# Third feed-forward down projection: low weight halves built by accumulating DMAs, with their completion signalling split by weight slot

A Trainium2 kernel in raw Bass, reviewed for correctness before it was run.

## The reference

~~~python
import math
import jax, jax.numpy as jnp
from jax import lax
import numpy as np
D_MODEL = 1024
BATCH = 1
SEQ = 512
DEPTH = 1
D_MIX = D_MODEL
HGRN_W = D_MIX // 2
CONV_W = D_MIX - HGRN_W
HGRN_HEADS = 4
HGRN_DV = HGRN_W // HGRN_HEADS
HGRN_DK = 128
HGRN_F = HGRN_HEADS * HGRN_DK
CONV_GROUPS = 8
CONV_K = 3
CHUNK = 64
MEM_LEN = 256
MEM_HEADS = 4
MEM_HD = D_MODEL // MEM_HEADS
D_FF = int(math.ceil(8 * D_MODEL / 3 / 256) * 256)
EPS = 1e-6
IN_COLS = 3 * HGRN_F // HGRN_F * 0 + HGRN_F + HGRN_F + HGRN_W + HGRN_W + 3 * CONV_W
def rms_norm(x, g):
    xf = x.astype(jnp.float32)
    y = xf * lax.rsqrt(jnp.mean(xf * xf, axis=-1, keepdims=True) + EPS)
    return (y * g.astype(jnp.float32)).astype(x.dtype)
def swiglu(h, w_gate, w_up, w_down):
    return (jax.nn.silu(h @ w_gate) * (h @ w_up)) @ w_down
def hgrn2_chunkwise(q, k, v, logf):
    b_, s_, h_, dk = q.shape
    dv = v.shape[-1]
    n = s_ // CHUNK
    def to_chunks(t):
        return t.astype(jnp.float32).reshape(b_, n, CHUNK, h_, t.shape[-1]).transpose(1, 0, 3, 2, 4)
    qc, kc, vc, lc = to_chunks(q), to_chunks(k), to_chunks(v), to_chunks(logf)
    bc = jnp.cumsum(lc, axis=-2)
    causal = jnp.tril(jnp.ones((CHUNK, CHUNK), dtype=bool))[None, None, :, :, None]
    def step(state, inp):
        qi, ki, vi, bi = inp
        diff = bi[:, :, :, None, :] - bi[:, :, None, :, :]
        decay = jnp.exp(jnp.where(causal, diff, -jnp.inf))
        scores = jnp.einsum('bhtk,bhsk,bhtsk->bhts', qi, ki, decay)
        o = jnp.einsum('bhts,bhsv->bhtv', scores, vi) + \
            jnp.einsum('bhtk,bhkv->bhtv', qi * jnp.exp(bi), state)
        b_last = bi[:, :, -1:, :]
        new_state = jnp.exp(b_last[:, :, 0, :])[..., None] * state + \
            jnp.einsum('bhsk,bhsv->bhkv', ki * jnp.exp(b_last - bi), vi)
        return new_state, o
    s0 = jnp.zeros((b_, h_, dk, dv), jnp.float32)
    _, o = lax.scan(step, s0, (qc, kc, vc, bc))
    return o.transpose(1, 0, 3, 2, 4).reshape(b_, s_, h_, dv)
def causal_depthwise_conv(u, w):
    s_ = u.shape[1]
    up = jnp.pad(u, ((0, 0), (CONV_K - 1, 0), (0, 0)))
    return sum(w[:, j] * up[:, j:j + s_, :] for j in range(CONV_K))
def first_inputs(seed: int = 0) -> dict:
    key = jax.random.key(seed)
    ks = jax.random.split(key, 24)
    L = DEPTH
    def w(k, shape, fan_in):
        return jax.random.normal(k, shape, jnp.float32) * fan_in ** -0.5
    def gain(k, shape):
        return 1.0 + 0.02 * jax.random.normal(k, shape, jnp.float32)
    return {
        "x": jax.random.normal(ks[0], (BATCH, SEQ, D_MODEL), jnp.float32),
        "mem": jax.random.normal(ks[1], (BATCH, MEM_LEN, D_MODEL), jnp.float32),
        "ffn1_norm": gain(ks[2], (L, D_MODEL)),
        "ffn1_gate": w(ks[3], (L, D_MODEL, D_FF), D_MODEL),
        "ffn1_up": w(ks[4], (L, D_MODEL, D_FF), D_MODEL),
        "ffn1_down": w(ks[5], (L, D_FF, D_MODEL), D_FF),
        "mix_norm": gain(ks[6], (L, D_MODEL)),
        "w_in": w(ks[7], (L, D_MODEL, IN_COLS), D_MODEL),
        "lb_param": 0.1 * jax.random.normal(ks[8], (L + 1, HGRN_F), jnp.float32),
        "hgrn_out_norm": gain(ks[9], (L, HGRN_W)),
        "conv_w": w(ks[10], (L, CONV_W, CONV_K), CONV_K),
        "w_out": w(ks[11], (L, D_MIX, D_MODEL), D_MIX),
        "xattn_norm": gain(ks[12], (L, D_MODEL)),
        "mem_norm": gain(ks[13], (L, D_MODEL)),
        "w_q_mem": w(ks[14], (L, D_MODEL, D_MODEL), D_MODEL),
        "w_kv_mem": w(ks[15], (L, D_MODEL, 2 * D_MODEL), D_MODEL),
        "w_o_mem": w(ks[16], (L, D_MODEL, D_MODEL), D_MODEL),
        "ffn2_norm": gain(ks[17], (L, D_MODEL)),
        "ffn2_gate": w(ks[18], (L, D_MODEL, D_FF), D_MODEL),
        "ffn2_up": w(ks[19], (L, D_MODEL, D_FF), D_MODEL),
        "ffn2_down": w(ks[20], (L, D_FF, D_MODEL), D_FF),
        "final_norm": gain(ks[21], (D_MODEL,)),
    }
def first_block(x, mem, ffn1_norm, ffn1_gate, ffn1_up, ffn1_down, mix_norm, w_in,
              lb_param, hgrn_out_norm, conv_w, w_out, xattn_norm, mem_norm,
              w_q_mem, w_kv_mem, w_o_mem, ffn2_norm, ffn2_gate, ffn2_up,
              ffn2_down, final_norm):
    b_, s_, _ = x.shape
    lb_all = jnp.cumsum(jax.nn.softmax(lb_param.astype(jnp.float32), axis=0), axis=0)
    for l in range(DEPTH):
        x = x + 0.5 * swiglu(rms_norm(x, ffn1_norm[l]), ffn1_gate[l], ffn1_up[l], ffn1_down[l])
        h = rms_norm(x, mix_norm[l])
        z = h @ w_in[l]
        o1 = HGRN_F; o2 = o1 + HGRN_F; o3 = o2 + HGRN_W; o4 = o3 + HGRN_W
        o5 = o4 + CONV_W; o6 = o5 + CONV_W
        zq, zf, zi, zg = z[..., :o1], z[..., o1:o2], z[..., o2:o3], z[..., o3:o4]
        zb, zc, zu = z[..., o4:o5], z[..., o5:o6], z[..., o6:]
        lb = lb_all[l]
        f = lb + (1.0 - lb) * jax.nn.sigmoid(zf.astype(jnp.float32))
        logf = jnp.log(f)
        kk = 1.0 - f
        q = jax.nn.silu(zq.astype(jnp.float32)) * HGRN_DK ** -0.5
        shp_k = (b_, s_, HGRN_HEADS, HGRN_DK)
        o_h = hgrn2_chunkwise(q.reshape(shp_k), kk.reshape(shp_k),
                              zi.reshape(b_, s_, HGRN_HEADS, HGRN_DV), logf.reshape(shp_k))
        g_h = hgrn_out_norm[l].astype(jnp.float32).reshape(HGRN_HEADS, HGRN_DV)
        o_h = o_h * lax.rsqrt(jnp.mean(o_h * o_h, axis=-1, keepdims=True) + EPS) * g_h
        y_hgrn = (o_h.reshape(b_, s_, HGRN_W) * jax.nn.silu(zg.astype(jnp.float32))).astype(x.dtype)
        y_conv = zb * causal_depthwise_conv(zc * zu, conv_w[l])
        x = x + jnp.concatenate([y_hgrn, y_conv.astype(x.dtype)], axis=-1) @ w_out[l]
        hq = rms_norm(x, xattn_norm[l])
        mn = rms_norm(mem, mem_norm[l])
        qm = (hq @ w_q_mem[l]).reshape(b_, s_, MEM_HEADS, MEM_HD)
        kv = mn @ w_kv_mem[l]
        km = kv[..., :D_MODEL].reshape(b_, MEM_LEN, MEM_HEADS, MEM_HD)
        vm = kv[..., D_MODEL:].reshape(b_, MEM_LEN, MEM_HEADS, MEM_HD)
        sc = jnp.einsum('bshd,bmhd->bhsm', qm.astype(jnp.float32), km.astype(jnp.float32)) * MEM_HD ** -0.5
        p = jax.nn.softmax(sc, axis=-1)
        att = jnp.einsum('bhsm,bmhd->bshd', p, vm.astype(jnp.float32)).astype(x.dtype)
        x = x + att.reshape(b_, s_, D_MODEL) @ w_o_mem[l]
        x = x + 0.5 * swiglu(rms_norm(x, ffn2_norm[l]), ffn2_gate[l], ffn2_up[l], ffn2_down[l])
    return rms_norm(x, final_norm)
MOBA_HEADS = 8
MOBA_HEAD_DIM = 64
MOBA_BLOCK = 256
MOBA_TOPK = 3
MOBA_Q_CHUNK = 16
MOBA_WIDTH = MOBA_HEADS * MOBA_HEAD_DIM
DIFF_HEADS = 4
DIFF_HEAD_DIM = 64
DIFF_Q_BLOCK = 128
DIFF_WIDTH = DIFF_HEADS * 2 * DIFF_HEAD_DIM
N_BRANCHES = 2
IN_COLS_2 = 3 * MOBA_WIDTH + 3 * DIFF_WIDTH + N_BRANCHES * D_MODEL
D_FF_2 = -(-8 * D_MODEL // (3 * 256)) * 256
NORM_EPS = 1e-6
SUBLN_EPS = 1e-5
ALIBI_MAX_BIAS = 8.0
NEG = -1e30
def rms_norm_2(x, g, eps=NORM_EPS):
    x32 = x.astype(jnp.float32)
    y = x32 * lax.rsqrt(jnp.mean(x32 * x32, axis=-1, keepdims=True) + eps)
    return (y * g.astype(jnp.float32)).astype(x.dtype)
def alibi_slopes():
    n = MOBA_HEADS + DIFF_HEADS
    slopes = 2.0 ** (-ALIBI_MAX_BIAS * np.arange(1, n + 1) / n)
    stride = n // DIFF_HEADS
    diff_idx = np.arange(DIFF_HEADS) * stride + (stride - 1)
    moba_idx = np.setdiff1d(np.arange(n), diff_idx)
    return (jnp.asarray(slopes[moba_idx], dtype=jnp.float32),
            jnp.asarray(slopes[diff_idx], dtype=jnp.float32))
def moba_attention(q, k, v, slopes):
    B, H, S, Dh = q.shape
    BS = MOBA_BLOCK
    nb = -(-S // BS)
    s_pad = nb * BS
    scale = Dh ** -0.5
    pad = ((0, 0), (0, 0), (0, s_pad - S), (0, 0))
    k_pad = jnp.pad(k, pad)
    v_pad = jnp.pad(v, pad)
    k_blocks = k_pad.reshape(B, H, nb, BS, Dh)
    v_blocks = v_pad.reshape(B, H, nb, BS, Dh)
    k_mean = jnp.mean(k_blocks.astype(jnp.float32), axis=3).astype(q.dtype)
    pos = jnp.arange(S)
    q_blk = pos // BS
    gate = jnp.einsum('bhtd,bhnd->bhtn', q, k_mean).astype(jnp.float32)
    is_past = jnp.arange(nb)[None, :] < q_blk[:, None]
    gate = jnp.where(is_past, gate, NEG)
    n_sel = max(1, min(MOBA_TOPK, nb - 1))
    _, sel = lax.top_k(gate, n_sel)
    sel_valid = jnp.arange(n_sel)[None, :] < q_blk[:, None]
    b_ix = jnp.arange(B)[:, None, None, None]
    h_ix = jnp.arange(H)[None, :, None, None]
    C = MOBA_Q_CHUNK
    sl = slopes[None, :, None, None, None]
    def chunk(c):
        t0 = c * C
        qc = lax.dynamic_slice_in_dim(q, t0, C, axis=2)
        sc = lax.dynamic_slice_in_dim(sel, t0, C, axis=2)
        vc = lax.dynamic_slice_in_dim(sel_valid, t0, C, axis=0)
        tq = t0 + jnp.arange(C)
        kg = k_blocks[b_ix, h_ix, sc]
        s_pos = sc[..., None] * BS + jnp.arange(BS)
        lp = jnp.einsum('bhcd,bhcnkd->bhcnk', qc, kg).astype(jnp.float32) * scale
        lp = lp - sl * (tq[:, None, None] - s_pos).astype(jnp.float32)
        lp = jnp.where(vc[:, :, None], lp, NEG).reshape(B, H, C, n_sel * BS)
        own0 = (t0 // BS) * BS
        ko = lax.dynamic_slice_in_dim(k_pad, own0, BS, axis=2)
        vo = lax.dynamic_slice_in_dim(v_pad, own0, BS, axis=2)
        so = own0 + jnp.arange(BS)
        dist_o = (tq[:, None] - so[None, :]).astype(jnp.float32)
        lo = jnp.einsum('bhcd,bhkd->bhck', qc, ko).astype(jnp.float32) * scale
        lo = lo - slopes[None, :, None, None] * dist_o
        lo = jnp.where(so[None, :] <= tq[:, None], lo, NEG)
        p = jax.nn.softmax(jnp.concatenate([lp, lo], axis=-1), axis=-1).astype(v.dtype)
        pp = p[..., :n_sel * BS].reshape(B, H, C, n_sel, BS)
        po = p[..., n_sel * BS:]
        vg = v_blocks[b_ix, h_ix, sc]
        return (jnp.einsum('bhcnk,bhcnkd->bhcd', pp, vg)
                + jnp.einsum('bhck,bhkd->bhcd', po, vo))
    outs = lax.map(chunk, jnp.arange(S // C))
    return outs.transpose(1, 2, 0, 3, 4).reshape(B, H, S, Dh)
def diff_attention(q1, q2, k1, k2, v, lam, slopes):
    B, H, S, d = q1.shape
    scale = d ** -0.5
    QB = DIFF_Q_BLOCK
    kpos = jnp.arange(S)
    def block(c):
        t0 = c * QB
        tq = t0 + jnp.arange(QB)
        bias = -slopes[:, None, None] * (tq[:, None] - kpos[None, :]).astype(jnp.float32)
        causal = kpos[None, :] <= tq[:, None]
        def probs(q, k):
            qc = lax.dynamic_slice_in_dim(q, t0, QB, axis=2)
            logits = jnp.einsum('bhqd,bhkd->bhqk', qc, k).astype(jnp.float32) * scale + bias[None]
            return jax.nn.softmax(jnp.where(causal, logits, NEG), axis=-1)
        a = probs(q1, k1) - lam * probs(q2, k2)
        return jnp.einsum('bhqk,bhke->bhqe', a.astype(v.dtype), v)
    outs = lax.map(block, jnp.arange(S // QB))
    return outs.transpose(1, 2, 0, 3, 4).reshape(B, H, S, 2 * d)
def second_inputs(seed: int = 0) -> dict:
    key = jax.random.key(seed)
    ks = jax.random.split(key, 17)
    L, D = DEPTH, D_MODEL
    def normal(k, shape, scale):
        return jax.random.normal(k, shape, dtype=jnp.float32) * scale
    def gain(k, n):
        return 1.0 + normal(k, (L, n), 0.05)
    return {
        'x': normal(ks[0], (BATCH, SEQ, D), 1.0),
        'norm_mix_pre_g': gain(ks[1], D),
        'w_in': normal(ks[2], (L, D, IN_COLS_2), D ** -0.5),
        'w_branch_a': normal(ks[3], (L, MOBA_WIDTH, D), MOBA_WIDTH ** -0.5),
        'w_branch_b': normal(ks[4], (L, DIFF_WIDTH, D), DIFF_WIDTH ** -0.5),
        'lam_q1': normal(ks[5], (L, DIFF_HEAD_DIM), 0.1),
        'lam_k1': normal(ks[6], (L, DIFF_HEAD_DIM), 0.1),
        'lam_q2': normal(ks[7], (L, DIFF_HEAD_DIM), 0.1),
        'lam_k2': normal(ks[8], (L, DIFF_HEAD_DIM), 0.1),
        'diff_subln_g': gain(ks[9], 2 * DIFF_HEAD_DIM),
        'w_out': normal(ks[10], (L, D, D), D ** -0.5),
        'norm_mix_post_g': gain(ks[11], D),
        'norm_ffn_pre_g': gain(ks[12], D),
        'w_gate': normal(ks[13], (L, D, D_FF_2), D ** -0.5),
        'w_up': normal(ks[14], (L, D, D_FF_2), D ** -0.5),
        'w_down': normal(ks[15], (L, D_FF_2, D), D_FF_2 ** -0.5),
        'norm_ffn_post_g': gain(ks[16], D),
    }
def second_block(x, norm_mix_pre_g, w_in, w_branch_a, w_branch_b, lam_q1, lam_k1, lam_q2, lam_k2,
              diff_subln_g, w_out, norm_mix_post_g, norm_ffn_pre_g, w_gate, w_up, w_down,
              norm_ffn_post_g):
    B, S, D = x.shape
    moba_slopes, diff_slopes = alibi_slopes()
    sizes = [MOBA_WIDTH] * 3 + [DIFF_WIDTH] * 3 + [D_MODEL] * N_BRANCHES
    split_at = [int(v) for v in np.cumsum(sizes)[:-1]]
    for l in range(DEPTH):
        lam_init = 0.8 - 0.6 * math.exp(-0.3 * l)
        h = rms_norm_2(x, norm_mix_pre_g[l])
        proj = h @ w_in[l]
        mq, mk, mv, dq, dk, dv, ga, gb = jnp.split(proj, split_at, axis=-1)
        def moba_heads(t):
            return t.reshape(B, S, MOBA_HEADS, MOBA_HEAD_DIM).transpose(0, 2, 1, 3)
        ya = moba_attention(moba_heads(mq), moba_heads(mk), moba_heads(mv), moba_slopes)
        ya = ya.transpose(0, 2, 1, 3).reshape(B, S, MOBA_WIDTH)
        dq = dq.reshape(B, S, DIFF_HEADS, 2, DIFF_HEAD_DIM).transpose(0, 2, 3, 1, 4)
        dk = dk.reshape(B, S, DIFF_HEADS, 2, DIFF_HEAD_DIM).transpose(0, 2, 3, 1, 4)
        dv = dv.reshape(B, S, DIFF_HEADS, 2 * DIFF_HEAD_DIM).transpose(0, 2, 1, 3)
        lam = (jnp.exp(jnp.sum(lam_q1[l].astype(jnp.float32) * lam_k1[l].astype(jnp.float32)))
               - jnp.exp(jnp.sum(lam_q2[l].astype(jnp.float32) * lam_k2[l].astype(jnp.float32)))
               + lam_init)
        yb = diff_attention(dq[:, :, 0], dq[:, :, 1], dk[:, :, 0], dk[:, :, 1], dv, lam, diff_slopes)
        yb = rms_norm_2(yb, diff_subln_g[l], SUBLN_EPS) * (1.0 - lam_init)
        yb = yb.transpose(0, 2, 1, 3).reshape(B, S, DIFF_WIDTH)
        merged = (jax.nn.sigmoid(ga) * (ya @ w_branch_a[l])
                  + jax.nn.sigmoid(gb) * (yb @ w_branch_b[l]))
        x = x + rms_norm_2(merged @ w_out[l], norm_mix_post_g[l])
        h = rms_norm_2(x, norm_ffn_pre_g[l])
        f = (jax.nn.silu(h @ w_gate[l]) * (h @ w_up[l])) @ w_down[l]
        x = x + rms_norm_2(f, norm_ffn_post_g[l])
    return x
def setup_inputs(seed=0):
    out = dict(first_inputs(seed))
    for name, value in second_inputs(seed + 1).items():
        if name != "x":
            out[name + "_2"] = value
    return out
def reference(
    x, mem, ffn1_norm, ffn1_gate, ffn1_up, ffn1_down, mix_norm, w_in, lb_param, hgrn_out_norm,
    conv_w, w_out, xattn_norm, mem_norm, w_q_mem, w_kv_mem, w_o_mem, ffn2_norm, ffn2_gate,
    ffn2_up, ffn2_down, final_norm, norm_mix_pre_g_2, w_in_2, w_branch_a_2, w_branch_b_2,
    lam_q1_2, lam_k1_2, lam_q2_2, lam_k2_2, diff_subln_g_2, w_out_2, norm_mix_post_g_2,
    norm_ffn_pre_g_2, w_gate_2, w_up_2, w_down_2, norm_ffn_post_g_2,
):
    x = first_block(
        x, mem, ffn1_norm, ffn1_gate, ffn1_up, ffn1_down, mix_norm, w_in, lb_param,
        hgrn_out_norm, conv_w, w_out, xattn_norm, mem_norm, w_q_mem, w_kv_mem, w_o_mem,
        ffn2_norm, ffn2_gate, ffn2_up, ffn2_down, final_norm,
    )
    return second_block(
        x, norm_mix_pre_g_2, w_in_2, w_branch_a_2, w_branch_b_2, lam_q1_2, lam_k1_2, lam_q2_2,
        lam_k2_2, diff_subln_g_2, w_out_2, norm_mix_post_g_2, norm_ffn_pre_g_2, w_gate_2,
        w_up_2, w_down_2, norm_ffn_post_g_2,
    )
_drawn_inputs = setup_inputs
def setup_inputs(seed=0):
    import zlib
    import numpy as np
    out = dict(_drawn_inputs(seed))
    spreads = {}
    factors = {'ffn1_norm': 3.141,
     'lb_param': 8.0,
     'hgrn_out_norm': 5.346,
     'xattn_norm': 8.0,
     'mem_norm': 8.0,
     'ffn2_norm': 5.593,
     'lam_q1_2': 4.186,
     'lam_k1_2': 3.546}
    for name, (base, spread) in spreads.items():
        noise = np.random.default_rng([zlib.crc32(name.encode()), seed]).standard_normal(out[name].shape)
        drawn = base * np.exp(spread * noise) if base else spread * noise
        out[name] = __import__('jax').numpy.asarray(drawn.astype(out[name].dtype))
    for name, factor in factors.items():
        out[name] = (out[name] * factor).astype(out[name].dtype)
    return out
~~~

## The kernel before

This version failed with a semaphore race:

~~~text
SemaphoreRace: Pool (I-1041) increments semaphore 105:w_added from 16 to 32 and is not ordered after DVE (I-11183)'s wait for it >= 16, which can be met by Pool (I-1039) (incremented it to 16) and also by this update: on hardware the wait may pass after either.
~~~

Parts that the change does not touch are left out, as marked.

~~~python
import math
from contextlib import ExitStack
import concourse.bass as bass
from concourse import mybir
F32 = mybir.dt.float32
F32R = mybir.dt.float32r
I32 = mybir.dt.int32
ACT = mybir.ActivationFunctionType
ALU = mybir.AluOpType
AX_X = mybir.AxisListType.X
P = 128
T = 512
D = 1024
C = D // P
TT = T // P
MEM = 256
FF = 2816
FC = FF // P
HEADS = 4
EPS = 1e-6
EPS_SUBLN = 1e-5
LAM_INIT = 0.8 - 0.6 * math.exp(0.0)
MASKED = 1e33
SLOPES = [2.0 ** (-8.0 * n / 12) for n in range(1, 13)]
DIFF_SLOPES = SLOPES[2::3]
MOBA_SLOPES = [s for n, s in enumerate(SLOPES) if n % 3 != 2]
LEVELS = 9
W = 2048
GAIN_ROWS = [("ffn1_norm", 8), ("mix_norm", 8), ("xattn_norm", 8), ("mem_norm", 8), ("ffn2_norm", 8),
             ("final_norm", 8), ("norm_mix_pre_g_2", 8), ("norm_mix_post_g_2", 8), ("norm_ffn_pre_g_2", 8),
             ("hgrn_out_norm", 4), ("diff_subln_g_2", 1), ("lb_param", 8)]
GAIN_AT = {}
for _name, _rows in GAIN_ROWS:
    GAIN_AT[_name] = sum(r for n, r in GAIN_ROWS[:len(GAIN_AT)])
GAINS = sum(r for _, r in GAIN_ROWS)
GATE_UNITS, DOWN_UNITS = FC, FC // 2
FFN_UNITS = GATE_UNITS + DOWN_UNITS
MIX1_UNITS, SQUARE_UNITS, MIX2_UNITS, BRANCH_UNITS = 14, 4, 20, 4
ATT_ORDER = (("q", 0), ("q", 1), ("v", 0), ("v", 1), ("q", 2), ("q", 3), ("v", 2), ("v", 3))
ATT_UNITS = len(ATT_ORDER)
ATT_BANK = (0, 2, 0, 0, 2, 0, 2, 2)
U_FFN1 = 0
U_MIX1 = U_FFN1 + FFN_UNITS
U_K = U_MIX1 + MIX1_UNITS
U_OUT1 = U_K + SQUARE_UNITS
U_ATT = U_OUT1 + SQUARE_UNITS
U_O = U_ATT + ATT_UNITS
U_FFN2 = U_O + SQUARE_UNITS
U_MIX2 = U_FFN2 + FFN_UNITS
U_BRANCH = U_MIX2 + MIX2_UNITS
U_OUT2 = U_BRANCH + BRANCH_UNITS
U_FFN3 = U_OUT2 + SQUARE_UNITS
UNITS = U_FFN3 + FFN_UNITS
ZQ, ZF, ZI, ZG, ZB, ZC, ZU = range(0, 3584, 512)
# ... lines 55 to 60 left out
STREAMS = [(0 if g == S_FFN1 else 2 if g == S_FINAL else 1) for g in range(7)]
SUMS_BEFORE = [sum(STREAMS[:g]) for g in range(7)]
R_FFN1, R_MIX1, R_ATT, R_FFN2, R_FINAL, R_MIX2, R_POST2, R_POST2B, R_FFN3 = range(9)
HALF = (slice(0, T // 2), slice(T // 2, T))
# ... lines 65 to 80 left out
TILE_AT = {3: 0, 2: 512, 0: 896, 1: 1024}
KEYS_AT = {0: 0, 1: 512, 3: 896, 2: 1024}
MAPS = 16
X_BANK = (4, 5, 6, 7, 2, 3, 4, 5)
def two_blocks(nc, a, out):
    with ExitStack() as ctx:
        def sem(name):
            return ctx.enter_context(nc.semaphore(name))
# ... lines 89 to 123 left out
        KB = 1024
# ... lines 125 to 137 left out
        cv = at("conv_out", [P, HEADS, T], F32, arena + 40 * KB)
        cu = at("conv_in", [P, HEADS, T + 2], F32, arena + 48 * KB)
        mnhi = at("mem_hi", [P, C, MEM], F32R, arena + 57 * KB)
        mnlo = at("mem_lo", [P, C, MEM], F32R, arena + 65 * KB)
        hsuf = at("hgrn_suffix", [P, T], F32, arena + 73 * KB)
        qk = [at(f"hgrn_qk{s}", [P, T], F32, arena + (75 + 2 * s) * KB) for s in range(2)]
        pt = at("hgrn_scores", [P, TT * 640], F32, arena + 79 * KB)
        s32 = at("hgrn_diag", [P, TT, 32], F32, arena + 89 * KB)
        osb = at("hgrn_o", [P, T], F32, arena + 89 * KB + 512)
        osq = at("hgrn_o_sq", [P, T], F32, arena + 91 * KB + 512)
        orstd = at("hgrn_o_rstd", [P, T], F32, arena + 93 * KB + 512)
        mem_tok = at("mem_tok", [P, 2, D], F32, arena + 79 * KB)
        memt = at("mem_t", [P, C, MEM], F32, arena + 48 * KB)
        memsq = at("mem_sq", [P, C, MEM], F32, arena + 40 * KB)
        kmh = at("mem_k_hi", [P, C, MEM], F32R, arena + 16 * KB)
        kml = at("mem_k_lo", [P, C, MEM], F32R, arena + 48 * KB)
        vmh = at("mem_v_hi", [P, 2, D], F32R, arena + 8 * KB)
        vml = at("mem_v_lo", [P, 2, D], F32R, arena)
        qx = at("att_q", [P, C, T], F32, arena + 24 * KB)
        px = at("att_p", [P, TT, MEM], F32, arena + 40 * KB)
        qxl = at("att_q_lo", [P, C, T], F32R, arena + 24 * KB)
        qxh = at("att_q_hi", [P, C, T], F32R, arena + 73 * KB)
        pth = at("att_pt_hi", [P, 2, T], F32R, arena + 44 * KB)
        ptl = at("att_pt_lo", [P, 2, T], F32R, arena + 89 * KB)
        ga = at("gate_a", [P, C, T], F32, arena)
        mq = at("moba_q", [P, HEADS, T], F32, arena + 16 * KB)
        dq = at("diff_q", [P, HEADS, T], F32, arena + 24 * KB)
        dk = at("diff_k", [P, HEADS, T], F32, arena + 32 * KB)
        dv = at("diff_v", [P, TT, T], F32, arena + 40 * KB)
        mk = at("moba_k", [P, HEADS, T], F32, arena + 48 * KB)
        kdh = at("map_kk_hi", [P, T], F32R, arena + 92 * KB)
        qst = at("map_q_hi_lo", [P, T], F32R, arena + 94 * KB)
        mv = at("moba_v", [P, TT, T], F32, arena + 56 * KB)
        gb = at("gate_b", [P, C, T], F32, arena + 48 * KB)
        mhi = at("merged_hi", [P, C, T], F32R, arena + 16 * KB)
        mlo = at("merged_lo", [P, C, T], F32R, arena + 32 * KB)
        pm = [at(f"map_p{s}", [P, 1280], F32, arena + (64 + 5 * s) * KB) for s in range(2)]
        ptm = at("map_pt", [P, 1280], F32, arena + 74 * KB)
        dist = at("distance", [P, T], F32, arena + 79 * KB)
        bias = [at(f"alibi{s}", [P, T], F32, arena + (81 + 2 * s) * KB) for s in range(2)]
        ysq = at("diff_y_sq", [P, T], F32, arena + 85 * KB)
        lastsq = at("last_squares", [P, C, T], F32, arena + 64 * KB)
        yrstd = at("diff_y_rstd", [P, T], F32, arena + 87 * KB)
        stat = at("map_stats", [P, 2, 4, 4], F32, arena + 89 * KB)
        lamv = at("lam_vectors", [P, 4, 64], F32, arena + 90 * KB)
        lams = at("lam_tmp", [P, 64], F32, arena + 91 * KB)
        assert arena_size >= 96 * KB
        def gain(name, c):
            return gains[:, GAIN_AT[name] + c:GAIN_AT[name] + c + 1]
        LB, LBE, OMLB, SUBG = 0, 24, 8, 12
        NLAM, LSUM, LEXP = 13, 16, 18
        SS, RT3 = 32, 44
        GG, RTOK, PG, XSQ = 48, 56, 64, 72
        bank = [ctx.enter_context(nc.psum_tensor(f"bank{b}", [P, 512], F32)) for b in range(8)]
        w_loaded = [sem("w_loaded0"), sem("w_loaded1")]
        w_hi_ready, w_lo_ready = sem("w_hi_ready"), sem("w_lo_ready")
        w_neg, w_added = sem("w_neg"), sem("w_added")
        unit_done = sem("unit_done")
        x_loaded = [[sem(f"x_loaded{half}_{i}") for i in range(TT)] for half in range(2)]
        first_loaded = [[sem(f"first_loaded{half}_{g}") for g in range(2)] for half in range(2)]
        first_hi, first_lo = sem("first_hi"), sem("first_lo")
        first_sq, first_diag = sem("first_sq"), sem("first_diag")
        gain1_loaded, gains_loaded, taps_loaded = sem("gain1_loaded"), sem("gains_loaded"), sem("taps_loaded")
        gain1_t, gain1_ready = sem("gain1_t"), sem("gain1_ready")
        mem_loaded, lam_loaded, stored = sem("mem_loaded"), sem("lam_loaded"), sem("stored")
        ident_steps, dist_steps = sem("ident_steps"), sem("dist_steps")
        gains_t, gains_ready, small_steps, lb_exp = sem("gains_t"), sem("gains_ready"), sem("small_steps"), sem("lb_exp")
        mask_iota, mask_steps = sem("mask_iota"), sem("mask_steps")
        x_turned, x_ready = sem("x_turned"), sem("x_ready")
        sq_ready, sq_added, sq_summed = sem("sq_ready"), sem("sq_added"), sem("sq_summed")
        ln_done, rstd_ready, final_steps = sem("ln_done"), sem("rstd_ready"), sem("final_steps")
        rstd_turned, rtok_ready = sem("rstd_turned"), sem("rtok_ready")
        n_hi_ready, n_ready, n_used = sem("n_hi_ready"), sem("n_ready"), sem("n_used")
        scaled, half_done = sem("scaled"), sem("half_done")
        gu_scaled, silu_ready, h_product = sem("gu_scaled"), sem("silu_ready"), sem("h_product")
        h_hi_ready, h_ready, down_done = sem("h_hi_ready"), sem("h_ready"), sem("down_done")
        m1_act, m1_dve, m1_fn = sem("m1_act"), sem("m1_dve"), sem("m1_fn")
        q_scaled, f_steps, logf_ready = sem("q_scaled"), sem("f_steps"), sem("logf_ready")
        conv_pad, conv_steps = sem("conv_pad"), sem("conv_steps")
        mem_turned, memt_ready, memsq_ready, mem_summed = sem("mem_turned"), sem("memt_ready"), sem("memsq_ready"), sem("mem_summed")
        mem_rstd, mem_scaled, mem_hi_ready, mem_ready = sem("mem_rstd"), sem("mem_scaled"), sem("mem_hi_ready"), sem("mem_ready")
        sums_ready, decay_ready, qk_ready, qk_used = sem("sums_ready"), sem("decay_ready"), sem("qk_ready"), sem("qk_used")
        diag_done = sem("diag_done")
        s32_steps, scores_dve, scores_act = sem("s32_steps"), sem("scores_dve"), sem("scores_act")
        o_done, o_copied, o_summed, o_rstd, y_steps = sem("o_done"), sem("o_copied"), sem("o_summed"), sem("o_rstd"), sem("y_steps")
        y1_hi, y1_ready, pt_zero = sem("y1_hi"), sem("y1_ready"), sem("pt_zero")
        qx_ready, sx_done, mx_ready, px_ready, px_norm = sem("qx_ready"), sem("sx_done"), sem("mx_ready"), sem("px_ready"), sem("px_norm")
        px_inv = sem("px_inv")
        tx_done, ptx_ready, ax_done, ax_read, ax_hi, ax_ready = sem("tx_done"), sem("ptx_ready"), sem("ax_done"), sem("ax_read"), sem("ax_hi"), sem("ax_ready")
        qx_scaled, qx_hi, km_hi, km_ready = sem("qx_scaled"), sem("qx_hi"), sem("km_hi"), sem("km_ready")
        vm_hi, vm_ready, ptx_hi = sem("vm_hi"), sem("vm_ready"), sem("ptx_hi")
        pair_loaded = [sem("pair_loaded0"), sem("pair_loaded1")]
        pair_hi, pair_ready = sem("pair_hi"), sem("pair_ready")
        v_done = sem("v_done")
        m2_act, m2_dve, m2_tanh = sem("m2_act"), sem("m2_dve"), sem("m2_tanh")
        lam_steps, lam_exp, bias_ready = sem("lam_steps"), sem("lam_exp"), sem("bias_ready")
        map_scores, map_max, map_neg, map_exp = sem("map_scores"), sem("map_max"), sem("map_neg"), sem("map_exp")
        map_inv, map_norm, map_turned, map_pt = sem("map_inv"), sem("map_norm"), sem("map_turned"), sem("map_pt")
        av_done, yb_sq, yb_summed, yb_rstd, y2_steps = sem("av_done"), sem("yb_sq"), sem("yb_summed"), sem("yb_rstd"), sem("y2_steps")
        ya_copied, yb_copied, y2_hi, y2_ready = sem("ya_copied"), sem("yb_copied"), sem("y2_hi"), sem("y2_ready")
        br_done, br_a, br_b, br_sum, br_hi, br_ready = sem("br_done"), sem("br_a"), sem("br_b"), sem("br_sum"), sem("br_hi"), sem("br_ready")
        ypost_ready, out_ready = sem("ypost_ready"), sem("out_ready")
        xt_turned, xt_ready, post_loaded = sem("xt_turned"), sem("xt_ready"), sem("post_loaded")
        y3_sq, y3_sum, y3_root, y3_scaled = sem("y3_sq"), sem("y3_sum"), sem("y3_root"), sem("y3_scaled")
        block = ctx.enter_context(nc.Block())
        def k_major(w):
            return w.rearrange("(k p) n -> p k n", p=P)
        def pairs(t, L, which):
            return t.rearrange("p (n two l) -> p n two l", two=2, l=L)[:, :, which, :]
        def m1_emptied(v):
            if v < 4:
                return m1_dve, 2 * v + 2
            if v < 6:
# ... lines 251 to 258 left out
        VALUES_BEFORE = {"mix1": 0, "att0": 3, "att1": 4, "moba": 5, "diff": 8}
# ... lines 260 to 378 left out
        def _(pool):
# ... lines 380 to 384 left out
            pool.iota(maskt[:, 1, :], [[1, 32]], base=0, channel_multiplier=0).then_inc(mask_iota, 1)
            def add_squares(g, chunks=range(1, C)):
                for c in chunks:
                    n = add_count(g, c)
                    pool.wait_ge(sq_ready, square_count(g, c))
                    if n > 1:
                        pool.wait_ge(sq_added, n - 1)
                    pool.tensor_tensor(sumsq[:, :], sumsq[:, :], sq[n % 2][:, :], ALU.add).then_inc(sq_added, 1)
            def hgrn_sums(h):
                pre, suf = hf[:, h, :], hsuf[:, :]
                if h:
                    pool.wait_ge(decay_ready, 2 * LEVELS * h)
                pool.memset(suf, 0.0).then_inc(sums_ready, 1)
                pool.wait_ge(logf_ready, h + 1)
                for l in range(LEVELS - 1):
                    L = 1 << l
                    n = T // (2 * L)
                    whole_odd = pairs(pre, L, 1)[:, :, L - 1:L].to_broadcast([P, n, L])
                    whole_even = pairs(pre, L, 0)[:, :, L - 1:L].to_broadcast([P, n, L])
                    pool.wait_ge(decay_ready, 2 * (LEVELS * h + l) + 2)
                    pool.wait_ge(sums_ready, 17 * h + 1 + 2 * l)
                    pool.tensor_tensor(pairs(suf, L, 0), pairs(suf, L, 0), whole_odd, ALU.add).then_inc(sums_ready, 1)
                    pool.wait_ge(sums_ready, 17 * h + 2 + 2 * l)
                    pool.tensor_tensor(pairs(pre, L, 1), pairs(pre, L, 1), whole_even, ALU.add).then_inc(sums_ready, 1)
            for i in range(TT):
                pool.wait_ge(first_sq, i + 1)
                pool.tensor_scalar(sumsq[:, i * P:(i + 1) * P], ident[:, :], small[:, XSQ + i:XSQ + i + 1], None,
                                   ALU.mult).then_inc(first_diag, 1)
            add_squares(S_MIX1)
            for n in range(3):
                pool.wait_ge(memsq_ready, n + 1)
                half = 4 >> n
                pool.tensor_tensor(memsq[:, 0:half, :], memsq[:, 0:half, :], memsq[:, half:2 * half, :],
                                   ALU.add).then_inc(memsq_ready, 1)
            pool.wait_ge(mem_turned, 4)
            pool.memset(pt[:, :], 0.0).then_inc(pt_zero, 1)
            for h in range(HEADS):
                hgrn_sums(h)
            for g in (S_ATT, S_FFN2, S_FINAL):
                add_squares(g)
            pool.wait_ge(unit_done, U_MIX2)
            pool.iota(dist[:, :], [[-1, T]], base=T - P, channel_multiplier=1,
                      allow_small_or_imprecise_dtypes=True).then_inc(dist_steps, 1)
            pool.wait_ge(dist_steps, 1)
            pool.affine_select(dist[:, :], dist[:, :], [[-1, T]], ALU.is_ge, MASKED, base=T - P,
                               channel_multiplier=1).then_inc(dist_steps, 1)
            pool.wait_ge(dist_steps, 2)
            for m in range(MAPS):
                if m >= 2:
                    pool.wait_ge(map_max, 4 * (m - 1))
                slope = MOBA_SLOPES[m] if m < 8 else DIFF_SLOPES[(m - 8) // 2]
                pool.tensor_scalar(bias[m % 2][:, :], dist[:, :], -slope, None, ALU.mult).then_inc(bias_ready, 1)
            down3 = a["w_down_2"][0].rearrange("(k p) n -> p k n", p=P)
            for n in range(2, DOWN_UNITS - 1):
                pool.wait_ge(w_neg, n - 1)
                pool.dma_start(wlo[(U_FFN3 + GATE_UNITS + n) % 2][:, :].rearrange("p (k n) -> p k n", k=2),
                               down3[:, 2 * n:2 * n + 2, :], accum_op=ALU.add).then_inc(w_added, 16)
        @block.tensor
        def _(pe):
            def products(acc, w_hi, w_lo, x_hi, x_lo, start, stop):
                pe.matmul(acc, w_hi, x_hi, start=start, stop=False)
                pe.matmul(acc, w_hi, x_lo, start=False, stop=False)
                return pe.matmul(acc, w_lo, x_hi, start=False, stop=stop)
            def unit_split(u):
                pe.wait_ge(w_lo_ready, u + 1)
            def dense_released(u, pair, xh, xl):
                unit_split(u)
                s = u % 2
                for m in range(2):
                    for k in range(C):
                        w0 = k * 256 + m * P
                        mm = products(bank[pair + m][:, :], whi[s][:, w0:w0 + P], wlo[s][:, w0:w0 + P],
                                      xh[:, k, :], xl[:, k, :], k == 0, k == C - 1)
                        if k == C - 1 or m:
                            mm.then_inc(unit_done if m and k == C - 1 else n_used, 1)
            def dense(u, pair, xh, xl, wait_x=None, width=T, hooks=None, order=range(C), released=0):
                unit_split(u)
                s = u % 2
                for n, k in enumerate(order):
                    if wait_x is not None:
                        wait_x(k)
                    for m in range(2):
                        w0 = k * 256 + m * P
                        mm = products(bank[pair + m][:, 0:width], whi[s][:, w0:w0 + P], wlo[s][:, w0:w0 + P],
                                      xh[:, k, :], xl[:, k, :], n == 0, n == C - 1)
                    if n == C - 1:
                        mm.then_inc(unit_done, 1)
                    elif n < released:
                        mm.then_inc(n_used, 1)
                    if hooks and n in hooks:
                        hooks[n]()
            def dense_half(u, first_bank, half, xh, xl, hooks=None):
                unit_split(u)
                s = u % 2
                for m in range(2):
                    for k in range(C):
                        w0 = k * 256 + m * P
                        mm = products(bank[first_bank + m][:, HALF[0]], whi[s][:, w0:w0 + P], wlo[s][:, w0:w0 + P],
                                      xh[:, k, HALF[half]], xl[:, k, HALF[half]], k == 0, k == C - 1)
                        if k == C - 1:
                            mm.then_inc(unit_done if m and half else half_done, 1)
                        if hooks and C * m + k in hooks:
                            hooks[C * m + k]()
            def dense_values(u, part, first_bank, xh, xl, tiles, hooks=None, free=None):
                unit_split(u)
                s = u % 2
                for i in range(tiles):
                    if free is not None and i == 2:
                        pe.wait_ge(*free)
                    acc, t0 = bank[first_bank + i][:, :], slice(i * P, i * P + P)
                    for kk in range(4):
                        k, w0 = 4 * part + kk, slice(kk * 512, kk * 512 + 512)
                        begin, end = part == 0 and kk == 0, part == 1 and kk == 3
# ... lines 498 to 972 left out
        def _(act):
# ... lines 974 to 1019 left out
            def ffn_steps(f, base):
# ... lines 1021 to 1045 left out
                if f == 2:
                    for n in range(DOWN_UNITS - 3):
                        split_unit(b + n)
                        act.wait_ge(w_hi_ready, b + n + 1)
                        act.activation(wlo[(b + n) % 2][:, :], whi[(b + n) % 2][:, :].bitcast(F32), ACT.Copy, scale=-1.0).then_inc(w_neg, 1)
                else:
                    with act.Fori(0, (DOWN_UNITS - 3) // 2) as i:
# ... lines 1053 to 1482 left out
        def _(dve):
# ... lines 1484 to 1495 left out
            def add_down(f, base, use, gain_at):
                for c in range(C):
                    if c < C - 1:
                        dve.wait_ge(down_done, (C - 1) * f + c + 1)
                    else:
                        dve.wait_ge(unit_done, base + FFN_UNITS)
                    dve.scalar_tensor_tensor(x[:, c, :], bank[c][:, :], 0.5, x[:, c, :], ALU.mult, ALU.add).then_inc(x_ready, 1)
                    if c:
                        lo(use, gain_at, c - 1)
                lo(use, gain_at, C - 1)
            def add_square(base, stage, use, name):
                for j in range(SQUARE_UNITS):
                    if j < 3:
                        split_unit(base + j + 2)
                    for c in (2 * j, 2 * j + 1):
                        if c == C - 2:
                            dve.wait_ge(n_used, C * stage + 1)
                        else:
                            dve.wait_ge(unit_done, base + j + 1)
                        dve.tensor_tensor(x[:, c, :], bank[c % 4][:, :], x[:, c, :], ALU.add).then_inc(x_ready, 1)
                        if c == C - 2:
                            for done in range(C - 2):
                                lo(use, named(name), done)
                for c in (C - 2, C - 1):
                    lo(use, named(name), c)
            def ffn_steps(f, base, root):
                h0 = FC * f
                def gate_up(par, half, j, jj, first):
                    if not isinstance(j, int) or j:
                        split(par, half)
                    dve.wait_ge(unit_done, 2 * half + (par - 1))
                    if not first:
                        dve.wait_ge(h_ready, j + (h0 - 1))
                    dve.tensor_tensor(sq[jj][:, :], bank[2 * jj][:, :], rstd[:, :], ALU.mult).then_inc(gu_scaled, 1)
                    dve.tensor_tensor(tmp[jj][:, :], bank[2 * jj + 1][:, :], rstd[:, :], ALU.mult).then_inc(gu_scaled, 1)
                    dve.wait_ge(silu_ready, j + (h0 + 1))
                    dve.wait_ge(gu_scaled, 2 * j + (2 * h0 + 2))
                    dve.tensor_tensor(tmp[jj][:, :], sq[jj][:, :], tmp[jj][:, :], ALU.mult).then_inc(h_product, 1)
                    dve.wait_ge(h_hi_ready, j + (h0 + 1))
                    if isinstance(j, int):
                        dst, hi = hlo[:, j, :], hhi[:, j, :].bitcast(F32)
                    else:
                        dst = hlo[:, bass.ds(j, 1), :].rearrange("p o t -> p (o t)")
                        hi = hhi[:, :, :].bitcast(F32)[:, bass.ds(j, 1), :].rearrange("p o t -> p (o t)")
                    dve.tensor_tensor(dst, tmp[jj][:, :], hi, ALU.subtract).then_inc(h_ready, 1)
                b = base + 2
                split_unit(b)
                dve.wait_ge(rstd_ready, root + 1)
                for j in range(2):
                    gate_up((b + j) % 2, (b + j) // 2, j, j, True)
                with dve.Fori(1, GATE_UNITS // 2) as i:
                    for j in range(2):
                        gate_up((b + j) % 2, i + (b + j) // 2, 2 * i + j, j, False)
                b = base + GATE_UNITS + 2
                if f == 2:
                    for n in range(DOWN_UNITS - 3):
                        dve.wait_ge(w_added, 16 * (n + 1))
                        dve.memset(lams[:, 0:1], 0.0).then_inc(w_lo_ready, 1)
                else:
                    with dve.Fori(0, (DOWN_UNITS - 3) // 2) as i:
                        for j in range(2):
                            split((b + j) % 2, i + (b + j) // 2)
                for n in (DOWN_UNITS - 3, DOWN_UNITS - 2):
                    split_unit(b + n)
            dve.wait_ge(mask_iota, 2)
            dve.tensor_scalar(maskt[:, 0, :], maskt[:, 0, :], 31, None, ALU.bitwise_and).then_inc(mask_steps, 1)
            dve.wait_ge(mask_steps, 1)
            dve.tensor_tensor(maskt[:, 2, :], maskt[:, 1, :], maskt[:, 0, :], ALU.is_gt).then_inc(mask_steps, 1)
            dve.tensor_tensor(masks[:, 0, :], maskt[:, 1, :], maskt[:, 0, :], ALU.bitwise_xor).then_inc(mask_steps, 1)
            dve.wait_ge(mask_steps, 3)
            for l in range(5):
                dve.scalar_tensor_tensor(masks[:, 1 + l, :], masks[:, 0, :], float(1 << l), maskt[:, 2, :],
                                         ALU.is_ge, ALU.mult).then_inc(mask_steps, 1)
            dve.wait_ge(mask_steps, 8)
            dve.tensor_scalar(masks[:, 0, :], masks[:, 0, :], 0.0, None, ALU.is_equal).then_inc(mask_steps, 1)
            dve.wait_ge(gain1_t, 1)
            dve.tensor_copy(gains[:, 0:C], bank[2][:, 0:C]).then_inc(gain1_ready, 1)
            dve.wait_ge(gain1_ready, 1)
            def first_split(half, g):
                cols = slice((C * g + 4 * half) * P, (C * g + 4 * half + 4) * P)
                dve.wait_ge(*((w_hi_ready, 1) if half and g else (first_hi, 2 * half + g + 1)))
                dve.tensor_tensor(wlo[0][:, cols], raw[0][:, cols], whi[0][:, cols].bitcast(F32),
                                  ALU.subtract).then_inc(w_lo_ready if half and g else first_lo, 1)
            for half in range(2):
                if half == 0:
                    first_split(0, 0)
                for c in range(4 * half, 4 * half + 4):
                    dve.wait_ge(n_hi_ready, c + 1)
                    dve.scalar_tensor_tensor(nlo[:, c, :], bank[X_BANK[c]][:, :], gain("ffn1_norm", c), nhi[:, c, :].bitcast(F32),
                                             ALU.mult, ALU.subtract).then_inc(n_ready, 1)
                    if c in (0, 4):
                        first_split(half, 1)
                if half == 0:
                    first_split(1, 0)
            split_unit(1)
            dve.wait_ge(gains_t, 1)
            dve.tensor_copy(gains[:, C:GAINS], bank[6][:, C:GAINS]).then_inc(gains_ready, 1)
            dve.wait_ge(gains_ready, 1)
            g0 = GAIN_AT["lb_param"]
            r0, r1 = gains[:, g0:g0 + 4], gains[:, g0 + 4:g0 + 8]
            dve.tensor_tensor(small[:, LB:LB + 4], r0, r1, ALU.max).then_inc(small_steps, 1)
            dve.wait_ge(small_steps, 1)
            dve.tensor_tensor(small[:, LBE:LBE + 4], r0, small[:, LB:LB + 4], ALU.subtract).then_inc(small_steps, 1)
            dve.tensor_tensor(small[:, LBE + 4:LBE + 8], r1, small[:, LB:LB + 4], ALU.subtract).then_inc(small_steps, 1)
            dve.tensor_scalar(small[:, SUBG:SUBG + 1], gain("diff_subln_g_2", 0), 1.0 - LAM_INIT, None, ALU.mult).then_inc(small_steps, 1)
            dve.tensor_tensor(small[:, GG:GG + C], gains[:, GAIN_AT["final_norm"]:GAIN_AT["final_norm"] + C],
                              gains[:, GAIN_AT["norm_mix_pre_g_2"]:GAIN_AT["norm_mix_pre_g_2"] + C], ALU.mult).then_inc(small_steps, 1)
            dve.tensor_scalar(small[:, PG:PG + C], gains[:, GAIN_AT["norm_mix_post_g_2"]:GAIN_AT["norm_mix_post_g_2"] + C],
                              0.5, None, ALU.mult).then_inc(small_steps, 1)
            ffn_steps(0, U_FFN1, R_FFN1)
            dve.wait_ge(lb_exp, 1)
            dve.tensor_tensor(small[:, LB:LB + 4], small[:, LBE:LBE + 4], small[:, LBE + 4:LBE + 8], ALU.add).then_inc(small_steps, 1)
            dve.wait_ge(small_steps, 7)
            dve.reciprocal(small[:, LB + 4:LB + 8], small[:, LB:LB + 4]).then_inc(small_steps, 1)
            dve.wait_ge(small_steps, 8)
            dve.tensor_tensor(small[:, LB:LB + 4], small[:, LBE:LBE + 4], small[:, LB + 4:LB + 8], ALU.mult).then_inc(small_steps, 1)
            dve.wait_ge(small_steps, 9)
            dve.tensor_scalar(small[:, OMLB:OMLB + 4], small[:, LB:LB + 4], -1.0, 1.0, ALU.mult, ALU.add).then_inc(small_steps, 1)
            dve.wait_ge(small_steps, 10)
            add_down(0, U_FFN1, N_MIX1, named("mix_norm"))
# ... lines 1616 to 1654 left out
            def convolve(c):
                dve.wait_ge(m1_dve, 16 + c + 1)
                dve.tensor_scalar(cv[:, c, :], cu[:, c, 0:T], convw[:, c, 0:1], None, ALU.mult).then_inc(conv_steps, 1)
                for j in (1, 2):
                    dve.wait_ge(conv_steps, 4 * c + j)
                    dve.scalar_tensor_tensor(cv[:, c, :], cu[:, c, j:T + j], convw[:, c, j:j + 1], cv[:, c, :],
                                             ALU.mult, ALU.add).then_inc(conv_steps, 1)
                dve.wait_ge(conv_steps, 4 * c + 3)
                dve.tensor_tensor(cv[:, c, :], cv[:, c, :], rstd[:, :], ALU.mult).then_inc(conv_steps, 1)
            for v in range(MIX1_UNITS + SQUARE_UNITS):
# ... lines 1665 to 1687 left out
                if v in (2, 3):
                    for h in (2 * (v - 2), 2 * (v - 2) + 1):
                        dve.wait_ge(m1_fn, 4 + h + 1)
                        dve.tensor_scalar(hf[:, h, :], hf[:, h, :], small[:, OMLB + h:OMLB + h + 1],
                                          small[:, LB + h:LB + h + 1], ALU.mult, ALU.add).then_inc(f_steps, 1)
                        dve.wait_ge(f_steps, 2 * h + 1)
                        dve.tensor_scalar(hk[:, h, :], hf[:, h, :], -1.0, 1.0, ALU.mult, ALU.add).then_inc(f_steps, 1)
                if v == 2:
                    dve.wait_ge(mem_rstd, 2)
# ... lines 1697 to 1821 left out
            for c in range(1, C):
                n = add_count(S_FINAL, c, 1)
                dve.wait_ge(sq_ready, square_count(S_FINAL, c, 1))
                dve.wait_ge(sq_added, n - 1)
                dve.tensor_tensor(rstd[:, :], rstd[:, :], sq[n % 2][:, :], ALU.add).then_inc(sq_added, 1)
            dve.wait_ge(rstd_ready, R_FINAL + 1)
            dve.tensor_tensor(tmp[0][:, :], sumsq[:, :], sumsq[:, :], ALU.mult).then_inc(final_steps, 1)
# ... lines 1829 to 1835 left out
            def difference_factor():
                dve.wait_ge(lam_loaded, 64)
                for n in range(2):
                    dve.tensor_tensor_reduce(lams[:, :], lamv[:, 2 * n, :], lamv[:, 2 * n + 1, :], 1.0, 0.0, ALU.mult, ALU.add,
                                             small[:, LSUM + n:LSUM + n + 1]).then_inc(lam_steps, 1)
                    dve.wait_ge(lam_steps, n + 1)
                dve.wait_ge(lam_exp, 1)
                dve.tensor_tensor(small[:, NLAM:NLAM + 1], small[:, LEXP + 1:LEXP + 2], small[:, LEXP:LEXP + 1], ALU.subtract).then_inc(lam_steps, 1)
                dve.wait_ge(lam_steps, 3)
                dve.tensor_scalar(small[:, NLAM:NLAM + 1], small[:, NLAM:NLAM + 1], -LAM_INIT, None, ALU.add).then_inc(lam_steps, 1)
                dve.wait_ge(lam_steps, 4)
            def map_maxima(m):
# ... lines 1848 to 1854 left out
                for n, i in enumerate((3, 2, 0, 1)):
# ... lines 1856 to 1859 left out
                    dve.tensor_tensor_reduce(pm[m % 2][:, TILE_AT[i]:TILE_AT[i] + w], b[:, col:col + w],
                                             bias[m % 2][:, (3 - i) * P:T], 1.0, -3.0e38, ALU.add, ALU.max,
                                             st[:, 0, i:i + 1]).then_inc(map_max, 1)
                dve.wait_ge(map_max, 4 * m + 4)
# ... lines 1864 to 1869 left out
            def map_softmax(m):
# ... lines 1871 to 1878 left out
                for n, i in enumerate((3, 2, 0, 1)):
                    w = P * (i + 1)
                    p_ = pm[m % 2][:, TILE_AT[i]:TILE_AT[i] + w]
                    if m >= 8 and m % 2:
                        dve.scalar_tensor_tensor(p_, p_, st[:, 3, i:i + 1], pm[0][:, TILE_AT[i]:TILE_AT[i] + w],
                                                 ALU.mult, ALU.add).then_inc(map_norm, 1)
                    else:
                        dve.tensor_scalar(p_, p_, st[:, 3, i:i + 1], None, ALU.mult).then_inc(map_norm, 1)
                dve.wait_ge(map_norm, 4 * m + 4)
            def branch(j):
                for m in range(4):
# ... lines 1890 to 1895 left out
                    if j < 2:
                        dve.scalar_tensor_tensor(ga[:, c, :], ga[:, c, :], 1.0, bank[m][:, :], ALU.add, ALU.mult).then_inc(br_a, 1)
                    else:
                        dve.scalar_tensor_tensor(gb[:, c, :], gb[:, c, :], 1.0, bank[(4 if j == 2 else 0) + m][:, :],
                                                 ALU.add, ALU.mult).then_inc(br_b, 1)
                        dve.wait_ge(br_b, c + 1)
                        dve.wait_ge(br_a, c + 1)
                        if c >= 2:
                            dve.wait_ge(br_ready, c - 1)
                        dve.tensor_tensor(tmp[c % 2][:, :], ga[:, c, :], gb[:, c, :], ALU.add).then_inc(br_sum, 1)
                        if m:
                            merged_lo(c - 1)
# ... lines 1908 to 1970 left out
            def post_sum(c, half=None):
                cols = slice(0, T) if half is None else HALF[half]
                dve.wait_ge(sq_ready, post_square(c, half or 0))
                dve.wait_ge(sq_added, post_add(c, half or 0) - 1)
                dve.tensor_tensor(sumsq[:, cols], sumsq[:, cols], sq[c % 2][:, cols], ALU.add).then_inc(sq_added, 1)
            def post_scaled(c, half):
                cols = HALF[half]
# ... lines 1978 to 1980 left out
            def post_half(half, between):
# ... lines 1982 to 1984 left out
                for c in range(C):
                    if c < C - 1:
                        post_scaled(c + 1, half)
                    dve.wait_ge(scaled, half_count(half, c))
                    dve.tensor_tensor(x[:, c, cols], tmp[c % 2][:, cols], x[:, c, cols], ALU.add).then_inc(x_ready, 1)
                    if c:
                        last_lo(c - 1, half)
# ... lines 1992 to 2016 left out
            for c in range(1, C):
                dve.wait_ge(sq_ready, last_square(c))
                dve.wait_ge(sq_added, last_add(c) - 1)
                dve.tensor_tensor(sumsq[:, :], lastsq[:, 0, :] if c == 1 else sumsq[:, :], lastsq[:, c, :], ALU.add).then_inc(sq_added, 1)
            ffn_steps(2, U_FFN3, R_FFN3)
            dve.wait_ge(post_loaded, 16)
            for i in range(TT):
                root = small[:, RT3 + i:RT3 + i + 1]
                dve.wait_ge(y3_sq, 2 * i + 2)
                dve.tensor_tensor(root, small[:, SS + 2 * i:SS + 2 * i + 1], small[:, SS + 2 * i + 1:SS + 2 * i + 2],
                                  ALU.add).then_inc(y3_sum, 1)
                for half in range(2):
                    cols = slice(T * half, T * half + T)
# ... lines 2030 to 2032 left out
                for half in range(2):
# ... lines 2034 to 2036 left out
                    dve.scalar_tensor_tensor(out_tok[:, i, cols], out_tok[:, i, cols], root, xt,
                                             ALU.mult, ALU.add).then_inc(out_ready, 1)
INPUTS = ["x", "mem", "ffn1_norm", "ffn1_gate", "ffn1_up", "ffn1_down", "mix_norm", "w_in", "lb_param",
          "hgrn_out_norm", "conv_w", "w_out", "xattn_norm", "mem_norm", "w_q_mem", "w_kv_mem", "w_o_mem",
# ... lines 2041 to 2044 left out
def kernel(**inputs):
# ... lines 2046 to 2050 left out
    for name in INPUTS:
        v = np.ascontiguousarray(inputs[name])
        arrays[f"in_{name}"] = v
        aps[name] = nc.dram_tensor(f"in_{name}", v.shape, mybir.dt.from_np(v.dtype), kind="ExternalInput").ap()
    out = nc.dram_tensor("out_dram", (1, T, D), F32, kind="ExternalOutput").ap()
# ... lines 2056 to 2059 left out
~~~

## The change

For the last feed-forward block, the low half of the eight down-projection weight units n = 2..9 is formed without a Vector subtraction. ScalarE writes the negated high half into `wlo`, and a GpSimd accumulating DMA adds the original weights from DRAM. VectorE only relays completion to TensorE through `w_lo_ready`. Completion is now counted on two semaphores, one per parity of the unit, so that each in-flight slot has its own count.

~~~diff
--- before.py
+++ after.py
@@ -190,9 +190,9 @@
         GG, RTOK, PG, XSQ = 48, 56, 64, 72
         bank = [ctx.enter_context(nc.psum_tensor(f"bank{b}", [P, 512], F32)) for b in range(8)]
         w_loaded = [sem("w_loaded0"), sem("w_loaded1")]
         w_hi_ready, w_lo_ready = sem("w_hi_ready"), sem("w_lo_ready")
-        w_neg, w_added = sem("w_neg"), sem("w_added")
+        w_neg, w_added = sem("w_neg"), [sem("w_added0"), sem("w_added1")]
         unit_done = sem("unit_done")
         x_loaded = [[sem(f"x_loaded{half}_{i}") for i in range(TT)] for half in range(2)]
         first_loaded = [[sem(f"first_loaded{half}_{g}") for g in range(2)] for half in range(2)]
         first_hi, first_lo = sem("first_hi"), sem("first_lo")
@@ -437,9 +437,9 @@
             down3 = a["w_down_2"][0].rearrange("(k p) n -> p k n", p=P)
             for n in range(2, DOWN_UNITS - 1):
                 pool.wait_ge(w_neg, n - 1)
                 pool.dma_start(wlo[(U_FFN3 + GATE_UNITS + n) % 2][:, :].rearrange("p (k n) -> p k n", k=2),
-                               down3[:, 2 * n:2 * n + 2, :], accum_op=ALU.add).then_inc(w_added, 16)
+                               down3[:, 2 * n:2 * n + 2, :], accum_op=ALU.add).then_inc(w_added[n % 2], 16)
         @block.tensor
         def _(pe):
             def products(acc, w_hi, w_lo, x_hi, x_lo, start, stop):
                 pe.matmul(acc, w_hi, x_hi, start=start, stop=False)
@@ -1548,9 +1548,9 @@
                         gate_up((b + j) % 2, i + (b + j) // 2, 2 * i + j, j, False)
                 b = base + GATE_UNITS + 2
                 if f == 2:
                     for n in range(DOWN_UNITS - 3):
-                        dve.wait_ge(w_added, 16 * (n + 1))
+                        dve.wait_ge(w_added[n % 2], 16 * (n // 2 + 1))
                         dve.memset(lams[:, 0:1], 0.0).then_inc(w_lo_ready, 1)
                 else:
                     with dve.Fori(0, (DOWN_UNITS - 3) // 2) as i:
                         for j in range(2):
~~~

## The check

The check is the build for the chip, then a run in the instruction-level simulator with its race detector on. The run must end, and the outputs must be finite and agree with the reference within bounds. The ways it can end:

A. it passes
B. a data race: two accesses to the same memory (SBUF, PSUM or DRAM) that nothing orders, a PSUM bank conflict among them
C. a semaphore race: a wait that different increments can meet, or an increment or clear that is not ordered with a wait and can change what the wait sees
D. deadlock or hang: instructions wait on each other for ever, whether the build finds the cycle, the simulator stops, or the run times out
E. NaN or inf turns up in an output or on the way
F. wrong values: finite, but they differ from the reference by more than the check allows
G. a read of memory that was never written or still holds another tile's data, or an access out of bounds
H. the build refuses the kernel: no space, an operand or instruction that the hardware rules do not allow, or a check of the builder such as low-precision accumulation
I. the chip stops the program with an error

## The review, before the run

**Counts on `w_added`.** `DOWN_UNITS` is 11. Pool runs n = 2..9, so four DMAs go to `w_added[0]` (2, 4, 6, 8) and four to `w_added[1]` (3, 5, 7, 9). DVE runs n = 0..7 and waits for `16 * (n // 2 + 1)`, which is 16, 16, 32, 32, 48, 48, 64, 64. Pool n and DVE n-2 share a parity, so every wait has its own DMA. The counts are right.

**Order on one parity.** The DMA with n = 4 raises `w_added[0]` from 16 to 32 and must follow DVE's wait for 16.
- That wait precedes the memset that raises `w_lo_ready`. PE waits on it before computing unit b.
- `unit_done` then lets ACT reuse the slot for unit b+2. ACT raises `w_neg` to 3, and Pool waits with `pool.wait_ge(w_neg, n - 1)`.
- The link through ACT's `split_unit` is not shown. `whi` cannot be reused safely without a `unit_done` wait there.

With that link the reported race is closed on both parities.

**`wlo` slots.** ACT writes `wlo[(b + n) % 2]`, Pool accumulates after `w_neg`, DVE waits for the full DMA count, and PE waits for `w_lo_ready`. With b = base + `GATE_UNITS` + 2, ACT's slot and Pool's slot agree. The next writer of a slot follows PE's `unit_done`. Safe.

**Layout.** `wlo` is viewed as two rows of 1024 and `down3[:, 2 * n:2 * n + 2, :]` is `[128, 2, 1024]`. Shape and unit agree.

**Raw weights.** DVE no longer reads `raw` for these eight units. `w_lo_ready` still follows ACT's read through `w_neg` and the DMA, so a reload gated on it stays ordered.

**Deadlock.** ACT's n needs PE's unit b+n-2, which needs memset n-2, which needs DMA n (DVE trip n-2). The chain only goes backwards. Safe.

**Numerics.** -hi + w gives the same low half as the Vector subtraction if the DMA adds in fp32 and rounds afterwards. If the source were rounded to F32R before the add, the low half would vanish. A small risk remains.

**Build.** The previous version reached the simulator, so the accumulating, casting DMA from Pool is accepted. The Trainium skill's DMA page ties both features to SWDGE, which is the Pool queue. The listed semaphores rise from 154 to 155. `w_added` had id 105, so if `w_loaded0` is the first semaphore they now run from 100 to 254. This is tight but probably fits.

**The relay memsets, which deserve the least trust.** All eight instances of `dve.memset(lams[:, 0:1], 0.0).then_inc(w_lo_ready, 1)` write the same column. Between memset 0 and memset 1 DVE only waits for `w_added[1] >= 16`.
- That count comes from DMA 3, which needs `w_neg >= 2`. ACT's second negation needs PE to have finished unit b-1, not unit b.
- Nothing on that path depends on memset 0 having completed. Memset 2 is ordered after memset 0 through PE, but not after memset 1.
- Neighbouring memsets are therefore write-after-write with only Vector program order between them.

The rest of the kernel does not rely on program order for such pairs:
- `difference_factor` waits on `lam_steps` between two reductions whose only shared output is `lams`.
- `gate_up` waits on `h_ready` before rewriting `tmp[jj]`.
- `branch` waits on `br_ready` before rewriting `tmp[c % 2]`.
- `hgrn_sums` waits on its own count before overwriting `pre`.

These waits protect only hazards within one engine, which suggests the detector demands them. The earlier run probably stopped before memset 1, so this pair was untested. Waiting on `w_lo_ready`, or giving each trip its own column, would close it.

The columns at arena + 91 KB clear the visible neighbours `lamv` and `kdh`. The hidden tiles of the last phase could not be checked.

Chances: A 0.36, B 0.46, C 0.04, D 0.02, E 0.01, F 0.05, G 0.01, H 0.04, I 0.01.

Forecast: B

## The result

The version failed with a data race.

~~~text
RaceCondition: Single-core race (core 0)
WRITE(lam_tmp_140) without proper synchronization with prior op WRITE(lam_tmp_140) which is DVE instruction #1212, but this WRITE is only synchronized with DVE instructions through #1210.
Prior Instruction I-11183 : DVE Memset wait:S[w_added0]>=16 out=[dt.float32@lam_tmp_140_set:[[64, 128], [1, 1]]] mode=Const constant=0  update:S[w_lo_ready]++1
Current Instruction I-11185 : DVE Memset wait:S[w_added1]>=16 out=[dt.float32@lam_tmp_140_set:[[64, 128], [1, 1]]] mode=Const constant=0  update:S[w_lo_ready]++1
~~~

## The repair

A later version passed the same check. Against the failing version:

~~~diff
--- before.py
+++ after.py
@@ -1544,19 +1544,19 @@
                 for j in range(2):
                     gate_up((b + j) % 2, (b + j) // 2, j, j, True)
                 with dve.Fori(1, GATE_UNITS // 2) as i:
                     for j in range(2):
                         gate_up((b + j) % 2, i + (b + j) // 2, 2 * i + j, j, False)
                 b = base + GATE_UNITS + 2
                 if f == 2:
                     for n in range(DOWN_UNITS - 3):
                         dve.wait_ge(w_added[n % 2], 16 * (n // 2 + 1))
-                        dve.memset(lams[:, 0:1], 0.0).then_inc(w_lo_ready, 1)
+                        dve.memset(small[:, (20 if n < 4 else 72) + n:(21 if n < 4 else 73) + n], 0.0).then_inc(w_lo_ready, 1)
                 else:
                     with dve.Fori(0, (DOWN_UNITS - 3) // 2) as i:
                         for j in range(2):
                             split((b + j) % 2, i + (b + j) // 2)
                 for n in (DOWN_UNITS - 3, DOWN_UNITS - 2):
                     split_unit(b + n)
             dve.wait_ge(mask_iota, 2)
             dve.tensor_scalar(maskt[:, 0, :], maskt[:, 0, :], 31, None, ALU.bitwise_and).then_inc(mask_steps, 1)
             dve.wait_ge(mask_steps, 1)
~~~

## Why

The fault is the relay instruction in `ffn_steps`, in the branch `if f == 2:`, a line that the change left as it was:

`dve.memset(lams[:, 0:1], 0.0).then_inc(w_lo_ready, 1)`

The memset exists to carry an increment of `w_lo_ready`. It needs some output, and all eight trips of `for n in range(DOWN_UNITS - 3)` use the same column of `lams`. Two trips in a row therefore write the same bytes, and the check wants the second ordered after the first by a semaphore.

The message names one such pair. A wait for `w_added[0]` at 16 occurs only in trip 0, because the threshold is `16 * (n // 2 + 1)`. A wait for `w_added[1]` at 16 occurs only in trip 1. So I-11183 is the memset of trip 0 and I-11185 the memset of trip 1.

The wait of trip 1 brings no knowledge of memset 0. It is met by the DMA that Pool issues at n = 3. That DMA waits for `w_neg` at 2, which is ACT's second negation, for unit b+1. The `wlo` slot of unit b+1 was last used by unit b-1. Memset 0 releases unit b, which lies later in TensorE's order. The chain thus reaches back to Vector work before memset 0, as the tool says: the write is "only synchronized with DVE instructions through #1210", while the prior write is #1212.

Trips two apart are different. Memset 2 needs the DMA at n = 4, hence the third negation, which reuses the slot of unit b. TensorE finishes unit b only after memset 0 has raised `w_lo_ready`. By the same count, each of the seven neighbouring pairs lacks an order. The tool reports the first of them.

The change under review did its own job. The semaphore race on `w_added` is not reported again, and the repair leaves the two semaphores and the wait `16 * (n // 2 + 1)` as they are. The memset line stood in the previous version too. There, trip 1 waited for 32 on the single semaphore, and the increment from 16 to 32 was the one that the tool objected to. Memset 1 could not have run by then, so the earlier failure hid this one.

The repair changes one line. Trips 0 to 3 write columns 20 to 23 of `small`, and trips 4 to 7 write columns 76 to 79. Each trip has its own column, so no two memsets overlap and there is no pair left to order. By the printed offsets these columns are free: `LEXP` uses 18 and 19, `LBE` starts at 24, and `XSQ` uses 72 to 75. The increment of `w_lo_ready` and its place after the DMA wait stay the same.

This removes the conflict itself and does not hide it. No wait is added, so the relay does not become slower by one. Keeping `lams` and waiting for the previous trip's `w_lo_ready` before each memset would order the pairs too, but leave the memsets on bytes that `x_tok_a` shares (not run).

The evidence does not settle which instructions #1210 and #1211 are. The body of ACT's `split_unit` is left out, so the link from unit b-1 to the second negation is inferred from slot reuse. The width of `small` is left out as well; only the passing run shows that column 79 is legal there.

## On a chip

To the order of this pair probably only the checker objects: both memsets write 0.0 to the same bytes, so either order leaves the same result. This rests on the code and on the Trainium skill's PSUM page, which calls VectorE's queue strict FIFO. The skill's measured same-engine hazard concerns reads after writes, which this pair does not have; no run on a chip is shown.

## The review in hindsight

The review was right in letter and in place. The deciding step was to ask what the second wait really proves: "That count comes from DMA 3, which needs `w_neg >= 2`. ACT's second negation needs PE to have finished unit b-1, not unit b." From that it concluded that nothing on the path depends on memset 0. It also separated neighbouring trips from trips two apart, which matches the pair in the message.

The second good step was to read the kernel's own habits as evidence of what the detector demands. The wait on `lam_steps` between two reductions that share only `lams` is the closest precedent, since it too guards a write after a write on one engine.

Two places could have been firmer. The review said the earlier run "probably stopped before memset 1". The old wait `16 * (n + 1)` is 32 in trip 1, and the old message names the increment from 16 to 32, so memset 1 could not have run before that increment, and these counts would have backed the claim. The `branch` example rests on `merged_lo`, whose body is left out, so it is weaker support than the other three.

## What to carry to other kernels

When an instruction exists only to raise a semaphore, check where its dummy output goes: a scratch column shared by all trips makes each trip after the first a write after a write, and where no wait or explicit drain orders the two this check objects even on VectorE alone and with equal values. One way out is a free column for each trip, as in the passing repair.

For each pair of neighbouring trips, follow the second wait back to its producer and ask whether that producer depended on the first trip. With two slots in flight the chain often reaches only two trips back.

When a race report is fixed, trace the code that the earlier run could not have reached, because the first report can hide what comes after it.
